# A change to a kernel

A Trainium2 kernel in raw Bass for eight cores. Each change is traced through the code before it is run; then its result is given, and at the end why.

## The inputs

From the reference program:

~~~python
D_MODEL = 2048
BATCH = 2
SEQ = 4096
DEPTH = 1
GLA_HEADS = 4
GLA_DK = D_MODEL // (2 * GLA_HEADS)
GLA_DV = D_MODEL // GLA_HEADS
GLA_RANK = 16
GLA_TAU = 16.0
GLA_CHUNK = 64
FOX_HEADS = 8
FOX_DH = 128
FOX_BLOCK = 128
D_FF = 5632
CONV_W = 3
PLE_DIM = 256
LN_EPS = 1e-5
RMS_EPS = 1e-6
ALPHA = (2 * DEPTH) ** 0.25
BETA = (8 * DEPTH) ** -0.25
GLA_QK = GLA_HEADS * GLA_DK
GLA_V = GLA_HEADS * GLA_DV
FOX_W = FOX_HEADS * FOX_DH
SPLITS = (GLA_QK, GLA_QK, GLA_V, GLA_V, GLA_RANK,
          FOX_W, FOX_W, FOX_W, FOX_HEADS,
          D_MODEL, D_MODEL)
N_IN = sum(SPLITS)
def setup_inputs(seed: int = 0) -> dict:
    key = jax.random.key(seed)
    ks = jax.random.split(key, 24)
    f32 = jnp.float32
    def nrm(k, shape, scale):
        return jax.random.normal(k, shape, f32) * scale
    L = DEPTH
    return {
        "x": nrm(ks[0], (BATCH, SEQ, D_MODEL), 1.0),
        "p": nrm(ks[1], (DEPTH, BATCH, SEQ, PLE_DIM), 1.0),
        "w_in": nrm(ks[2], (L, D_MODEL, N_IN), D_MODEL ** -0.5),
        "w_gla_lr": nrm(ks[3], (L, GLA_RANK, GLA_QK), GLA_RANK ** -0.5),
        "b_gla_lr": nrm(ks[4], (L, GLA_QK), 0.1),
        "gla_norm_g": 1.0 + nrm(ks[5], (L, GLA_DV), 0.02),
        "b_forget": jax.random.uniform(ks[6], (L, FOX_HEADS), f32, 1.0, 5.0),
        "w_branch_gla": nrm(ks[7], (L, GLA_V, D_MODEL), GLA_V ** -0.5),
        "w_branch_fox": nrm(ks[8], (L, FOX_W, D_MODEL), FOX_W ** -0.5),
        "w_out": nrm(ks[9], (L, D_MODEL, D_MODEL), BETA * D_MODEL ** -0.5),
        "ln1_g": 1.0 + nrm(ks[10], (L, D_MODEL), 0.02),
        "ln1_b": nrm(ks[11], (L, D_MODEL), 0.02),
        "w_gate": nrm(ks[12], (L, D_MODEL, D_FF), D_MODEL ** -0.5),
        "w_up": nrm(ks[13], (L, D_MODEL, D_FF), D_MODEL ** -0.5),
        "conv_w": nrm(ks[14], (L, CONV_W, D_FF), CONV_W ** -0.5),
        "conv_b": nrm(ks[15], (L, D_FF), 0.02),
        "w_down": nrm(ks[16], (L, D_FF, D_MODEL), BETA * D_FF ** -0.5),
        "ln2_g": 1.0 + nrm(ks[17], (L, D_MODEL), 0.02),
        "ln2_b": nrm(ks[18], (L, D_MODEL), 0.02),
        "w_ple_gate": nrm(ks[19], (L, D_MODEL, D_MODEL), D_MODEL ** -0.5),
        "w_ple_proj": nrm(ks[20], (L, PLE_DIM, D_MODEL), BETA * PLE_DIM ** -0.5),
    }
~~~

## The kernel

This version passes the check below. Parts that the changes do not touch are left out, as marked.

~~~python
import numpy as np
import concourse.bass as bass
import concourse.mybir as mybir
from concourse.bass_utils import run_bass_kernel_spmd
F32 = mybir.dt.float32
BF16 = mybir.dt.bfloat16
AF = mybir.ActivationFunctionType
ALU = mybir.AluOpType
D = 2048
S_LEN = 4096
NWIN = 4098
NOWN = 1026
# ... lines 13 to 19 left out
DC = 16
# ... lines 21 to 25 left out
C_GQ, C_GK, C_GV, C_GR, C_GLR = 0, 1024, 2048, 4096, 6144
C_FQ, C_FK, C_FV, C_FF, C_MA, C_MB = 6160, 7184, 8208, 9232, 9240, 11288
FOX_TILES = [(512 * k, 512) for k in range(6)] + [(OWN0 + 342 * k, 342) for k in range(3)]
NRT = OWN0 // 512
# ... lines 30 to 45 left out
    def up(self, name, *key, by=1):
        s = self.get(name)
        self.now[name] += by
        self.value[name, key] = self.now[name]
        return s, by
    def on(self, name, *key):
        return self.get(name), self.counted.get((name, key), 1)
# ... lines 53 to 58 left out
class Ring:
    def __init__(self, banks):
        self.banks, self.n, self.freed = banks, 0, {}
    def take(self):
        bank = self.banks[self.n % len(self.banks)]
        self.n += 1
        return bank, self.freed.pop(bank, None)
    def freed_by(self, bank, *signal):
        self.freed[bank] = signal
def emit(nc, F):
    def din(name, shape, dt=F32):
        return nc.dram_tensor(name, list(shape), dt, kind="ExternalInput").ap()
# ... lines 71 to 76 left out
    x512 = din("x512", [6, 128, DC * 512])
    x342 = din("x342", [3, 128, DC * 342])
    xr = din("xr", [NRT, 128, DC * 512])
    xtok = din("xtok", [NXC, 128, NPRE * 256])
    reset_own_d = din("reset_own", [128, NOWN])
    w_fox = din("w_fox", [4, 3, 128, DC * 256])
# ... lines 83 to 89 stand in the diff
    blr_d = din("blr", [128, 8])
    gn_d = din("gn", [128, 4])
    bf_d = din("bfor", [128, 8])
    w_bg = din("w_branch_gla", [DC, 128, D])
    w_bf = din("w_branch_fox", [DC, 128, 1024])
    w_out = din("w_out", [DC, 128, D])
# ... lines 96 to 109 left out
    def panel(tile, kc):
        return tile.rearrange("p (k n) -> p k n", k=kc)
    NA_BYTES = 212736
    arena = nc.alloc_sbuf_tensor("arena", [128, NA_BYTES // 4], F32)
    top = [0]
    def sb(shape, dt, at=None):
        n = 1
        for s_ in shape[1:]:
            n *= s_
        nbytes = n * (2 if dt == BF16 else 4)
        off = (top[0] if at is None else at) + 31
        off = off // 32 * 32
        assert off + nbytes <= NA_BYTES, (off, nbytes)
        top[0] = off + nbytes
        v = arena[0:shape[0], off // 4:(off + nbytes) // 4]
        if dt == BF16:
            v = v.bitcast(BF16)
        if len(shape) == 3:
            v = v.rearrange("p (a b) -> p a b", a=shape[1])
        elif len(shape) == 4:
            v = v.rearrange("p (a b c) -> p a b c", a=shape[1], b=shape[2])
        return v
    psum = nc.alloc_psum_tensor("psum", [128, 8 * 512], F32)[:, :]
    ps = [psum[:, 512 * i:512 * i + 512] for i in range(8)]
    pairs = [psum[:, 1024 * i:1024 * i + 1024].rearrange("p (a n) -> p a n", a=2) for i in range(2)]
    bank_of = {}
    ident = sb([128, 128], BF16)
# ... lines 137 to 145 left out
    nblr = sb([128, 8], F32)
# ... lines 147 to 151 left out
    wlr = sb([32, 1024], BF16)
    WG16 = sb([128, DC, 16], BF16)
    ones33 = sb([128, NBLK], F32)
    assert top[0] <= 12288
    C0, C1, CEPS_LN, CEPS_RMS = (cst[:, i:i + 1] for i in range(4))
    OFF_XT = 12288
    OFF_OFT = OFF_XT + 32832
    OFF_OGT = OFF_OFT + 16416
    OFF_LOCAL = OFF_OGT + 32832
    XT = sb([128, DC, NOWN], BF16, at=OFF_XT)
    OFT = sb([128, 8, NOWN], BF16, at=OFF_OFT)
    OGT = sb([128, 16, NOWN], BF16, at=OFF_OGT)
    XTF = [XT.rearrange("p a b -> p (a b)")[:, i * DC * 512:(i + 1) * DC * 512].rearrange("p (a b) -> p a b", a=DC)
           for i in range(2)]
    KT = [sb([128, 2, NWIN], BF16, at=OFF_OGT + 16392 * k) for k in range(2)]
    VA = [sb([128, NBLK, 2, 130], BF16, at=OFF_LOCAL if k == 0 else None) for k in range(2)]
    QT = [sb([128, 2, NOWN], BF16) for _ in range(2)]
# ... lines 169 to 178 left out
    TMP = [sb([128, 1026], F32) for _ in range(2)]
    OP = sb([128, 3, 130], F32)
    RD = sb([128, 4], F32)
    ON = [sb([128, 3, 128], BF16) for _ in range(2)]
    t8 = sb([128, 32], F32)
    OFF_WF = top[0]
# ... lines 185 to 201 stand in the diff
    KHt = sb([128, NQ, 256], BF16)
    Vh = sb([128, NQ, 512], BF16)
    Lb = [sb([128, NOWN], F32) for _ in range(2)]
    Bb = [sb([128, NOWN], F32) for _ in range(2)]
# ... lines 206 to 268 left out
    n_it = len(items)
# ... lines 270 to 282 left out
    def fox_groups(g):
        for ti, (t0, n) in enumerate(FOX_TILES):
            nb = len(tile_blks(t0, n))
            yield from (("k", ti, h) for h in range(2))
            yield from (("v", ti, tb) for tb in range(nb))
            if g == 0:
                yield "ff", ti, 0
            if t0 >= OWN0:
                yield from (("q", ti, h) for h in range(2))
# ... lines 292 to 297 stand in the diff
        alone = 6 if g == 1 else 0
        cols = [0] * alone + [256 if what == "v" else FOX_TILES[ti][1] for what, ti, k in todo[alone:]]
        done = 0
        def step(kk):
            yield ("att", kk)
            if kk == 2 and g >= 2:
                yield ("turn", g - 2)
        for j, p in enumerate(todo):
            if g == 0 and p == ("ff", 0, 0):
                yield ("consts",)
            for dc in range(DC):
                upto = (sum(cols[:j]) * DC + cols[j] * dc) * n_steps // (sum(cols) * DC) if sum(cols) else 0
                for kk in range(done, upto):
                    yield from step(kk)
                done = max(done, upto)
# ... lines 313 to 327 stand in the diff
    panel_end = {}
    for h in range(4):
# ... lines 330 to 333 left out
    for grp in range(2):
# ... lines 335 to 367 left out
    def barrier(e, me, k):
        e.drain().then_inc(*F.up("end_" + me, k))
        for other in ("pe", "act", "dve", "pool", "sp"):
            if other != me:
                e.wait_ge(*F.on("end_" + other, k))
    def pe_program(pe):
        ring = Ring([6, 7])
# ... lines 375 to 390 left out
        ring = Ring([0, 1, 2])
        turned = Ring([6, 7])
# ... lines 393 to 458 left out
        for h in range(4):
# ... lines 460 to 486 left out
            for half in range(2):
                w = WPG[bufno["r%d" % half, h]]
                pe.wait_ge(*F.on("wg_in%d" % bufno["r%d" % half, h], "r%d" % half, h))
                for v2 in range(2):
                    for ai, (a, n) in enumerate(tiles3):
# ... lines 492 to 494 left out
                        step = vc * 3 + ai
# ... lines 496 to 500 left out
        ring = Ring([0, 1, 2, 3, 4, 5])
        ring.n = (max(bank_of["gr", 3, 3, 2], 0) + 1) % 6
        ring.freed = pending | {3: ("gla_dve", "os", 3, NQ - 1), 4: ("gla_dve", "state", 3, NQ - 2, 0), 5: ("gla_dve", "state", 3, NQ - 2, 1)}
# ... lines 504 to 521 left out
        ring = Ring(list(range(8)))
# ... lines 523 to 539 left out
        def up(grp, fl, ai):
            w, (a, n) = wp4(("up", grp, fl), DC), ttiles(NREAL)[ai]
            if ai == 0:
                panel_ready(("up", grp, fl))
            project(("up", grp, fl, ai), ("out_up", grp, fl, ai), 128, n, lambda dc: w[:, dc, :],
                    lambda dc: X1b[:, dc, HALO + a:HALO + a + n], DC)
        for grp in range(2):
            first = 0
            if grp == 0:
# ... lines 549 to 558 left out
                first = 2
# ... lines 560 to 589 left out
        for k, (dch, ai) in enumerate(ple_order):
            if k >= 4:
                ple_proj(dch, ai)
            ple_gate(dch, ai)
            if k == 0:
                pe_sums(pe, ring, 2, 1, SACC2[:, 512:1024], QACC2[:, 512:1024], "ln_dve")
# ... lines 596 to 601 stand in the diff
                    pe_fox_project(pe, project, ring, g, *args)
                elif what == "cum":
                    pe.wait_ge(*F.on("lf", 8))
                    for k, m in enumerate((tri, ones)):
                        pe.matmul(ps[k][:, 0:NBLK * 8], lhsT=m, rhs=LF.rearrange("p b h -> p (b h)"), start=True, stop=True).then_inc(
# ... lines 607 to 612 stand in the diff
                    pe_fox_attend(pe, slots, g - 1, args[0])
    def pe_fox_project(pe, project, ring, g, what, ti, k, part):
        t0, n = FOX_TILES[ti]
        (xb, X), (wk, wv, wq) = fox_x(g, ti), WF[g % 2]
# ... lines 617 to 650 left out
    def pe_fox_attend(pe, slots, g, kk):
        K, V, Q = KT[g % 2], VA[g % 2], QT[g % 2]
# ... lines 653 to 680 left out
        if kk >= 2:
# ... lines 682 to 684 left out
            first, last = it == first_it[kind, h, t], it == last_it[kind, h, t]
# ... lines 686 to 706 left out
            m.then_inc(*F.up("pv", g, it))
# ... lines 708 to 710 left out
    def pe_fox_turn(pe, slots, g, h, t):
        slot, busy = slots.take()
# ... lines 713 to 716 left out
        for i in range(3):
            m = pe.transpose(pairs[slot][:, 0, i * 57:i * 57 + 57].bitcast(BF16), ON[(h * 3 + t) % 2][0:QB, i, :], ident[0:QB, 0:QB])
        m.then_inc(*F.up("grp", "ot", g, h, t))
# ... lines 720 to 771 stand in the diff
            pe.wait_ge(*F.on("xk_in%d" % (xc % 3), xc))
            for k in range(4):
                bank, busy = ring.take()
# ... lines 775 to 777 left out
                for b in range(NPRE):
                    m = pe.matmul(ps[bank], lhsT=XK[xc % 3][:, b, k // 2 * 128:k // 2 * 128 + 128], rhs=KH[:, b, k % 2 * 512:k % 2 * 512 + 512],
                                  start=(b == 0), stop=(b == NPRE - 1))
                m.then_inc(*F.up("pre_pe", "pm", xc, k))
# ... lines 782 to 787 stand in the diff
            bank_of["ln", which, what, ai] = bank
            if busy:
                pe.wait_ge(*F.on(*busy))
            pe.wait_ge(*F.on(by, what + "acc", which, ai, down_last[-1] if which == 2 and ai else DC - 1))
# ... lines 792 to 794 left out
    def act_program(act):
        for g in range(5):
            for what, *args in fox_order(g):
                if what == "proj":
                    if args[3] == DC - 1:
                        act_fox_project(act, g, *args[:3])
                elif what == "consts":
# ... lines 802 to 807 stand in the diff
            act.wait_ge(*F.on("grp", "glr", ai))
            if ai == 0:
                act.wait_ge(*F.on("glr0"))
            act.copy(out=GLR[0:16, a:a + n], in_=ps[bank_of["glr", ai]][0:16, 0:n]).then_inc(*F.up("gla_act", "glr", ai))
# ... lines 812 to 814 left out
        for h in range(4):
# ... lines 816 to 819 left out
            for tb in range(NQ):
                if tb in (1, 4) and h < 3:
                    act_decays(act, h + 1, tb // 4)
                if tb % 2:
                    act.wait_ge(*F.on("grp", "gv", h, 1, tb))
                    act.copy(out=Vh[0:QB, tb, 256:512], in_=ps[bank_of["gv", h, 1, tb]][0:QB, 0:256]).then_inc(*F.up("gla_act", "v", h, 1, tb))
# ... lines 826 to 828 left out
                act.copy(out=KHt[0:QB, tb, :], in_=ps[bank_of["kt", h, tb]][0:QB, 0:128].bitcast(BF16)).then_inc(*F.up("gla_act", "kt", h, tb))
            act_state(act, h, 0)
            for vc in range(4):
                for ai, (a, n) in enumerate(tiles3):
                    step = vc * 3 + ai
# ... lines 834 to 836 left out
                    act.activation(out=SG[:, vc, a:a + n], in_=ps[bank_of["gr", h, vc, ai]][:, 0:n], func=AF.Silu, scale=1.0,
                                   bias=C0).then_inc(*F.up("gla_act", "sg", h, vc, ai))
# ... lines 839 to 873 left out
        for grp in range(2):
# ... lines 875 to 901 left out
        for k, (dch, ai) in enumerate(ple_order):
            act.wait_ge(*F.on("ln_act", "x2", ai, dch))
            act.activation(out=R2[:, dch, ai * 512:ai * 512 + 512], in_=R2[:, dch, ai * 512:ai * 512 + 512], func=AF.Identity,
                           scale=ln2g[:, dch:dch + 1], bias=ln2b[:, dch:dch + 1]).then_inc(*F.up("ln_act", "x2f", k))
# ... lines 906 to 963 left out
    def act_softplus(act, h):
        for kc in range(2):
            for ai, (a, n) in enumerate(tiles3):
# ... lines 967 to 969 left out
                act.activation(out=Lb[kc][:, a:a + n], in_=ps[bank_of["z", h, kc, ai]][:, 0:n], func=AF.Exp, scale=-1.0,
                               bias=nblr[:, h * 2 + kc:h * 2 + kc + 1]).then_inc(*F.up("gla_act", "z", h, kc, ai))
            act.wait_ge(*F.on("gla_act", "z", h, kc, 2))
            act.activation(out=Lb[kc], in_=Lb[kc], func=AF.Ln, scale=1.0, bias=C1).then_inc(*F.up("gla_act", "lsp", h, kc))
    def act_decays(act, h, kc):
        act.wait_ge(*F.on("gla_dve", "bcum", h, kc))
        act.activation(out=EBL[:, h % 2, kc, 0:NQ], in_=Bb[kc].rearrange("p (b t) -> p b t", t=QB)[:, :, QB - 1], func=AF.Exp,
                       scale=-1.0 / 16, bias=C0).then_inc(*F.up("gla_act", "ebl", h, kc))
# ... lines 978 to 980 left out
    def act_state(act, h, tb):
# ... lines 982 to 990 left out
        act.copy(out=Sbf[tb % 2], in_=Sst).then_inc(*F.up("gla_act", "sbf", h, tb))
    def act_squares(act, h, tb):
# ... lines 993 to 995 left out
        act.activation(out=JUNK[0:QB], in_=OS[0:QB, tb, :], func=AF.Square, scale=1.0, bias=C0[0:QB], accum_out=SS[0:QB, tb:tb + 1]).then_inc(
            *F.up("gla_act", "ss", h, tb))
    def act_norm_out(act, h):
        act.wait_ge(*F.on("gla_act", "ss", h, NQ - 1))
        act.activation(out=RS[0:QB, 0:NQ], in_=SS[0:QB, 0:NQ], func=AF.Ln, scale=1.0 / 512, bias=CEPS_RMS[0:QB]).then_inc(*F.up("gla_act", "lnss", h))
        act.wait_ge(*F.on("gla_act", "lnss", h))
        act.activation(out=RS[0:QB, 0:NQ], in_=RS[0:QB, 0:NQ], func=AF.Exp, scale=-0.5, bias=C0[0:QB]).then_inc(*F.up("gla_act", "rs", h))
        act.wait_ge(*F.on("gla_act", "rs", h))
        for tb in range(NQ):
            if tb >= 2:
                act.wait_ge(*F.on("gla_pe", "t", h, tb - 2))
# ... lines 1007 to 1036 stand in the diff
        act.wait_ge(*F.on("ln_act", "lnvar", which, ai))
        act.activation(out=RS, in_=RS, func=AF.Exp, scale=-0.5, bias=C0).then_inc(*F.up("ln_act", "rstd", which, ai))
    def act_affine1(act, ai, dch):
        a, n = ttiles(NOWN)[ai]
        act.wait_ge(*F.on("ln_dve", "xn", 1, ai, dch))
        act.activation(out=X1b[:, dch, a:a + n], in_=R1[:, dch, a:a + n], func=AF.Identity, scale=ln1g[:, dch:dch + 1],
                       bias=ln1b[:, dch:dch + 1]).then_inc(*F.up("ln_act", "x1", ai, dch))
    def act_affine2(act, ai, dch):
        act.wait_ge(*F.on("ln_dve", "xn", 2, ai, dch))
        act.activation(out=X2b[:, dch, HALO + ai * 512:HALO + ai * 512 + 512], in_=R2[:, dch, ai * 512:ai * 512 + 512], func=AF.Identity,
                       scale=ln2g[:, dch:dch + 1], bias=ln2b[:, dch:dch + 1]).then_inc(*F.up("ln_act", "x2", ai, dch))
    def dve_program(dve):
        dve.memset(wlr[:], 0.0).then_inc(*F.up("wlr0"))
        dve.memset(ones[:], 1.0)
        dve.memset(ones33[:], 1.0)
        for i, v in enumerate((0.0, 1.0, 1e-5, 1e-6)):
# ... lines 1053 to 1058 stand in the diff
                dve.memset(VA[g % 2][:, :, :, 128:130], 1.0).then_inc(*F.up("va1", g))
            for what, *args in fox_order(g):
                if what == "proj":
                    if args[3] == DC - 1:
                        dve_fox_project(dve, g, *args[:3])
                elif what == "cum":
                    dve_fox_sums(dve)
                elif what == "consts":
                    dve.wait_ge(*F.on("consts_sp"))
                    dve.tensor_scalar(out=nblr[:], in0=nblr[:], scalar1=-1.0, scalar2=None, op0=ALU.mult)
# ... lines 1069 to 1079 stand in the diff
            for kc in range(2):
                for ai, (a, n) in enumerate(tiles3):
                    step = kc * 6 + ai * 2
                    dve.wait_ge(*F.on("grp", "gk", h, kc, ai))
                    dve.wait_ge(*F.on("gla_act", "en", h, kc))
                    if step == 0 and h:
                        dve.wait_ge(*F.on("gla_pe", "a", h - 1, NQ - 1))
                    dve.tensor_tensor(out=KNT[:, kc, a:a + n], in0=ps[bank_of["gk", h, kc, ai]][:, 0:n], in1=Lb[kc][:, a:a + n], op=ALU.mult).then_inc(
# ... lines 1088 to 1094 left out
                    dve.scalar_tensor_tensor(out=QPT[:, kc, a:a + n], in0=ps[bank_of["gq", h, kc, ai]][:, 0:n], scalar=256.0 ** -0.5,
                                             in1=Bb[kc][:, a:a + n], op0=ALU.mult, op1=ALU.mult).then_inc(*F.up("gla_dve", "qhat", h, kc, ai))
# ... lines 1097 to 1179 left out
        for grp in range(2):
# ... lines 1181 to 1212 left out
                    dve.tensor_tensor(out=HB[:, fl, a:a + n], in0=ps[bank_of["up", grp, fl, ai]][:, 0:n], in1=GE[:, a:a + n], op=ALU.mult).then_inc(
                        *F.up("out_up", grp, fl, ai))
# ... lines 1215 to 1247 left out
        for k, (dch, ai) in enumerate(ple_order):
# ... lines 1249 to 1254 left out
            dve.tensor_tensor(out=YO[k % 4], in0=ps[bank_of["pp", dch, ai]], in1=SGT[k % 2], op=ALU.mult).then_inc(*F.up("out_pp", k))
            dve.wait_ge(*F.on("out_pp", k))
            dve.wait_ge(*F.on("ln_act", "x2f", k))
            dve.tensor_tensor(out=YO[k % 4], in0=YO[k % 4], in1=R2[:, dch, ai * 512:ai * 512 + 512], op=ALU.add).then_inc(*F.up("yo", k))
            if k == 0:
                dve_stats(dve, 2, 1, 512, MU2, RS2)
        barrier(dve, "dve", 6)
    def dve_sums(dve, h, kc):
# ... lines 1263 to 1265 left out
        dve.tensor_tensor_scan(out=Bb[kc], data0=reset_own, data1=Lb[kc], initial=0.0, op0=ALU.mult, op1=ALU.add).then_inc(
# ... lines 1267 to 1273 left out
    def dve_gated(dve, h, tb):
        dve.wait_ge(*F.on("gla_pe", "t", h, tb))
        dve.wait_ge(*F.on("gla_act", "sg", h, 3, 2))
        for vc in range(4):
            dve.scalar_tensor_tensor(out=OGT[:, h * 4 + vc, tb * QB:(tb + 1) * QB], in0=ps[bank_of["t", h, tb]][:, vc * 57:vc * 57 + 57].bitcast(BF16),
# ... lines 1279 to 1320 stand in the diff
            b0, nb = tile_blks(t0, n)[0], len(tile_blks(t0, n))
            rows = blk(b0)[1]
# ... lines 1323 to 1325 left out
            dve.tensor_tensor(out=t8[0:rows, 0:nb * 8].rearrange("p (b h) -> p b h", b=nb),
                              in0=ps[bank_of["ff", g, ti, k]][0:rows, 0:nb * 8].rearrange("p (b h) -> p b h", b=nb),
                              in1=bfor[0:rows].unsqueeze(1).broadcast_to([rows, nb, 8]), op=ALU.add).then_inc(*F.up("out_ff", ti))
# ... lines 1329 to 1367 left out
        if kk in (0, 20):
# ... lines 1369 to 1451 left out
    def pool_program(pool):
        def fox_tile(g, ti, q):
            xb, X = fox_x(g, ti)
            src = panel(x512[ti] if ti < 6 else x342[ti - 6], DC)
            pool.dma_start(out=X[:, 4 * q:4 * q + 4, :], in_=src[:, 4 * q:4 * q + 4, :]).then_inc(*F.up("x_in%d%d" % (xb, q), g, ti, by=16))
        def fox_weights(g, k):
            pool.dma_start(out=WF[g % 2][k], in_=panel(w_fox[g, k], DC)).then_inc(*F.up("w%s_in%d" % ("kvq"[k], g % 2), g, by=16))
        for q in range(4):
            fox_tile(0, 0, q)
            pool.dma_start(out=WF[0][0][:, 4 * q:4 * q + 4, :], in_=panel(w_fox[0, 0], DC)[:, 4 * q:4 * q + 4, :]).then_inc(
                *F.up("wk0_in%d" % q, by=16))
        fox_weights(0, 1)
        pool.dma_start(out=WFF, in_=panel(w_ff, DC)).then_inc(*F.up("wff_in", by=16))
        pool.dma_start(out=ident[:], in_=ident_d).then_inc(*F.up("consts_pool", 0, by=16))
        pool.dma_start(out=trib[:], in_=tri_d).then_inc(*F.up("consts_pool", 1, by=16))
        pool.wait_ge(*F.on("wlr0"))
        pool.dma_start(out=wlr[0:16, :], in_=w_lr).then_inc(*F.up("consts_pool", 2, by=16))
        for g in range(4):
            for ti in range(len(FOX_TILES)):
                if (g, ti) == (0, 2):
                    pool.wait_ge(*F.on("consts_pool", 2))
                    barrier(pool, "pool", 0)
                if g or ti:
                    if g * 9 + ti >= 2:
                        pool.wait_ge(*F.on("grp", *x_last[(g, ti - 2) if ti >= 2 else (g - 1, ti + 7)]))
# ... lines 1477 to 1479 left out
                    fox_weights(0, 2)
                if g == 0 and ti >= 7:
# ... lines 1482 to 1505 stand in the diff
            elif xc >= 3:
                pool.wait_ge(*F.on("pre_pe", "pm", xc - 3, 3))
            pool.dma_start(out=XK[xc % 3], in_=xtok[xc].rearrange("p (b n) -> p b n", b=NPRE)).then_inc(*F.up("xk_in%d" % (xc % 3), xc, by=16))
            if xc == 5:
                for g in range(4):
                    pool.dma_start(out=XT[:, 4 * g:4 * g + 4, :], in_=xT_v[:, 4 * g:4 * g + 4, OWN0:NWIN]).then_inc(*F.up("xt_in%d" % g, by=16))
        for i, p in enumerate(gla_panels):
            what, h = p
            if i >= 4:
                pool.wait_ge(*F.on("grp", *panel_end[gla_panels[i - 4]]))
# ... lines 1516 to 1522 stand in the diff
            for k, (src, kc) in enumerate(((w_ma, DC), (w_mb, DC), (w_bg, DC), (w_bf, 8))):
                if dch >= 2:
                    pool.wait_ge(*F.on("grp", "m%d" % k, dch - 2, 2))
                elif k == 0:
                    pool.wait_ge(*F.on("grp", *(("gr", 3, 3, 2) if dch else ("s0", 3, 1, 1))))
                pool.dma_start(out=WM[dch % 2][k], in_=panel(src[dch], kc)).then_inc(*F.up("wm_in%d%d" % (dch % 2, k), dch, by=16))
            if dch == 1:
                pool.wait_ge(*F.on("gla_dve", "og", 3, NQ - 1, 3))
            if 2 <= dch < N_BESIDE + 2:
                pool.dma_start(out=WO[dch - 2], in_=w_out[dch - 2]).then_inc(*F.up("wo_in%d" % (dch - 2), dch - 2, by=16))
        barrier(pool, "pool", 3)
        for dch in range(N_BESIDE, DC):
            pool.dma_start(out=WO[dch], in_=w_out[dch]).then_inc(*F.up("wo_in%d" % dch, dch, by=16))
        def mlp_panel(i):
# ... lines 1537 to 1543 left out
            pool.dma_start(out=wp4(p, kc), in_=panel(src, kc)).then_inc(*F.up("wf_in%d" % (i % 4), *p, by=16))
# ... lines 1545 to 1578 left out
    def sp_program(sp):
        small = ((tri, tri_d), (kmask, kmask_d), (halo, halo_d), (nblr, blr_d), (gn, gn_d), (bfor, bf_d),
# ... lines 1581 to 1599 left out
    for program, engine in for_engines:
# ... lines 1601 to 1608 left out
def kernel(x, p, w_in, w_gla_lr, b_gla_lr, gla_norm_g, b_forget, w_branch_gla, w_branch_fox, w_out,
# ... lines 1610 to 1615 left out
    def tiles(w, n):
        w = np.asarray(w, f)
        r, c = w.shape
        return np.ascontiguousarray(w.reshape(r // 128, 128, c // n, n).transpose(2, 1, 0, 3).reshape(c // n, 128, r // 128 * n))
    wi = np.asarray(w_in, f)[0]
    wd = np.asarray(w_down, f)[0]
    shared = {
        "ident": np.eye(128, dtype=f),
        "tri": np.ascontiguousarray(np.triu(np.ones((128, 128), f))),
        "reset_own": np.ascontiguousarray(np.tile((np.arange(NOWN) % QB != 0).astype(f)[None, :], (128, 1))),
# ... lines 1626 to 1632 stand in the diff
        "w_gla_lr": np.ascontiguousarray(np.asarray(w_gla_lr, f)[0]),
        "blr": pc(np.asarray(b_gla_lr)[0], 8),
        "gn": pc(np.asarray(gla_norm_g)[0], 4),
        "bfor": np.ascontiguousarray(np.tile(np.asarray(b_forget, f)[0][None, :], (128, 1))),
        "w_branch_gla": tiles(np.asarray(w_branch_gla, f)[0], 128),
        "w_branch_fox": tiles(np.asarray(w_branch_fox, f)[0], 128),
# ... lines 1639 to 1667 left out
        m["xr"] = np.stack([tiles(back[512 * t:512 * t + 512].T, 512)[0] for t in range(NRT)])
# ... lines 1669 to 1681 left out
~~~

## The check

Each version is built for the chip and then run in the instruction-level simulator with its race detector on. The run must end, and the outputs must be finite and agree with the reference within bounds. A version can fail by a data race, a semaphore race, a deadlock, NaN or inf, wrong values, a read of memory that it has not written, or a refusal by the build. The simulator fills memory that was never written with NaN and refuses most reads of bytes that still belong to an earlier tile.

## Change 1, to the kernel above

~~~diff
--- before.py
+++ after.py
@@ -83,7 +83,7 @@
     w_ff = din("w_ff", [128, DC * 8])
     w_glr = din("w_glr", [128, DC * 16])
     w_gla = {"k": din("w_gk", [4, 128, DC * 256]), "q": din("w_gq", [4, 128, DC * 256]),
-             "K": din("w_gkk", [128, DC * 1024]), "v": din("w_gv", [8, 128, DC * 256]), "r": din("w_gr", [8, 128, DC * 256])}
+             "K": din("w_gkk", [8, 128, DC * 128]), "v": din("w_gv", [8, 128, DC * 256]), "r": din("w_gr", [8, 128, DC * 256])}
     w_ma = din("w_ma", [DC, 128, D])
     w_mb = din("w_mb", [DC, 128, D])
     w_lr = din("w_gla_lr", [16, 1024])
@@ -185,17 +185,18 @@
     WF = [[sb([128, DC, 256], BF16) for _ in range(3)] for _ in range(2)]
     assert top[0] <= NA_BYTES
     MT = [sb([128, DC, 256], BF16, at=OFF_OGT + h * 8208) for h in range(4)]
-    CP = [sb([128, 513], F32, at=OFF_OGT + c * 2080) for c in range(8)]
+    CPA = sb([128, 8 * 513], F32, at=OFF_OGT)
+    CP = [CPA[:, c * 513:(c + 1) * 513] for c in range(8)]
     KH = sb([128, NPRE, 1024], BF16, at=OFF_LOCAL)
     XK = [sb([128, NPRE, 256], BF16)]
-    GLRP = [sb([32, 512], BF16) for _ in range(2)]
+    OFF_WGK = OFF_WF
+    WGK = [sb([128, DC, 128], BF16, at=OFF_WGK + 4096 * c) for c in range(8)]
+    GLRP = [sb([32, 512], BF16, at=NA_BYTES - 8192 if k == 0 else None) for k in range(2)]
     LP = [sb([128, 512], F32) for _ in range(2)]
     KHF = [sb([128, 512], BF16) for _ in range(2)]
-    OFF_WGK = top[0]
-    assert OFF_WGK >= OFF_WF
-    WGK = sb([128, DC, 1024], BF16)
+    assert top[0] <= NA_BYTES
     XK += [sb([128, NPRE, 256], BF16, at=OFF_WGK + 12288 * k) for k in range(2)]
-    OFF_PANELS = OFF_WGK + 8192
+    OFF_PANELS = OFF_WGK + 9920
     KNT = sb([128, 2, NOWN], BF16, at=OFF_LOCAL)
     QPT = sb([128, 2, NOWN], BF16)
     KHT = sb([128, 2, NOWN], BF16)
@@ -292,6 +293,8 @@
     def fox_x(g, ti):
         k, n = (g * 9 + ti) % 2, FOX_TILES[ti][1]
         return k, XTF[k].rearrange("p a b -> p (a b)")[:, 0:DC * n].rearrange("p (a b) -> p a b", a=DC)
+    steps = [(t, c) for t in range(NRT) for c in range(8)]
+    PT = 16
     def fox_order(g):
         todo = list(fox_groups(g)) if g < 4 else []
         n_steps = n_it + 2 if g else 0
@@ -313,15 +316,35 @@
                 yield ("proj", *p, dc)
             if g == 1 and j == 0:
                 yield ("cum",)
+        if g == 4:
+            yield ("pglr", 0)
+            yield ("pz", 0)
+            for i in range(PT):
+                for dc in range(DC):
+                    upto = (i * DC + dc) * n_steps // (PT * DC)
+                    for kk in range(done, upto):
+                        yield from step(kk)
+                    done = upto
+                    if dc == 3 and i:
+                        yield ("pt", i - 1)
+                    if dc == 4:
+                        yield ("pdec", i)
+                    if dc == 8 and i + 1 < PT:
+                        yield ("pz", i + 1)
+                    if dc == 12 and i % 8 == 6 and i + 2 < PT:
+                        yield ("pglr", i // 8 + 1)
+                    yield ("pk", i, dc)
+                yield ("khf", i)
         for kk in range(done, n_steps):
             yield from step(kk)
+        if g == 4:
+            yield ("pt", PT - 1)
     def fox_by(g, what, ti, k):
         return "act" if k % 2 == 0 else "dve"
     x_last = {}
     for g in range(4):
         for p in fox_groups(g):
             x_last[g, p[1]] = (p[0], g, p[1], p[2])
-    steps = [(t, c) for t in range(NRT) for c in range(8)]
     tiles3 = ttiles(NOWN)
     gla_panels = [(what, h) for h in range(4) for what in ("k", "q", "v0", "v1", "r0", "r1")]
     bufno = {p: i % 4 for i, p in enumerate(gla_panels)}
@@ -596,6 +619,7 @@
         barrier(pe, "pe", 6)
     def pe_fox(pe, project, ring):
         slots = Ring([0, 1])
+        first, second = Ring([6]), Ring([7])
         for g in range(5):
             for what, *args in fox_order(g):
                 if what == "proj":
@@ -607,6 +631,18 @@
                             *F.up("grp", "cum", k))
                 elif what == "consts":
                     barrier(pe, "pe", 0)
+                elif what == "pglr":
+                    pe_pre_glr(pe, second, args[0])
+                elif what == "pz":
+                    pe_pre_z(pe, second, args[0])
+                elif what == "pk":
+                    pe_pre_k(pe, first, *args)
+                elif what == "pt":
+                    pe_pre_turn(pe, second, args[0])
+                elif what == "khf":
+                    pass
+                elif what == "pdec":
+                    pass
                 elif what == "turn":
                     pe_fox_turn(pe, slots, args[0], 1, 2)
                 else:
@@ -720,52 +756,19 @@
         slots.freed_by(slot, "att_dve", "oft", g, h * 3 + t)
     def pe_prefix(pe):
         small, big, turned = Ring([0, 1]), Ring([2, 3, 4, 5]), Ring([6, 7])
-        pe.wait_ge(*F.on("wg16_in"))
         lag = 3
-        for i in range(len(steps) + lag):
+        for i in range(PT, len(steps) + lag):
             if i < len(steps):
                 t, c = steps[i]
-                X = XTF[t % 2]
-                for t2 in [0] if i == 0 else [t + 1] if c == 6 and t + 1 < NRT else []:
-                    bank, busy = small.take()
-                    bank_of["pglr", t2] = bank
-                    if busy:
-                        pe.wait_ge(*F.on(*busy))
-                    for dc in range(DC):
-                        if dc % 4 == 0:
-                            pe.wait_ge(*F.on("xr_in%d%d" % (t2 % 2, dc // 4), t2))
-                        m = pe.matmul(ps[bank][0:16, :], lhsT=WG16[:, dc, :], rhs=XTF[t2 % 2][:, dc, :], start=(dc == 0), stop=(dc == DC - 1))
-                    m.then_inc(*F.up("pre_pe", "pglr", t2))
-                    small.freed_by(bank, "pre_act", "pglr", t2)
-                bank, busy = small.take()
-                bank_of["pz", i] = bank
-                if busy:
-                    pe.wait_ge(*F.on(*busy))
-                if c == 0:
-                    pe.wait_ge(*F.on("pre_act", "pglr", t))
-                pe.matmul(ps[bank], lhsT=wlr[:, c * 128:c * 128 + 128], rhs=GLRP[t % 2], start=True, stop=True).then_inc(*F.up("pre_pe", "pz", i))
-                small.freed_by(bank, "pre_act", "pz", i)
-                bank, busy = big.take()
-                bank_of["pk", i] = bank
-                if busy:
-                    pe.wait_ge(*F.on(*busy))
-                if i == 0:
-                    pe.wait_ge(*F.on("wgk_in"))
+                if c == 6 and t + 1 < NRT:
+                    pe_pre_glr(pe, small, t + 1)
+                elif i == PT:
+                    pe_pre_glr(pe, small, t)
+                pe_pre_z(pe, small, i)
                 for dc in range(DC):
-                    m = pe.matmul(ps[bank], lhsT=WGK[:, dc, c * 128:c * 128 + 128], rhs=X[:, dc, :], start=(dc == 0), stop=(dc == DC - 1))
-                m.then_inc(*F.up("pre_pe", "pk", i))
-                big.freed_by(bank, "pre_dve", "khf", i)
-            if i >= lag:
-                k = i - lag
-                bank, busy = turned.take()
-                bank_of["pt", k] = bank
-                if busy:
-                    pe.wait_ge(*F.on(*busy))
-                pe.wait_ge(*F.on("pre_dve", "khf", k))
-                for b in range(4):
-                    m = pe.transpose(ps[bank][:, b * 64:b * 64 + 64].bitcast(BF16), KHF[k % 2][:, b * 128:b * 128 + 128], ident)
-                m.then_inc(*F.up("pre_pe", "pt", k))
-                turned.freed_by(bank, "pre_dve", "kh", k)
+                    pe_pre_k(pe, big, i, dc)
+            if i >= PT + lag:
+                pe_pre_turn(pe, turned, i - lag)
         ring = Ring(list(range(8)))
         pe.wait_ge(*F.on("pre_dve", "kh", len(steps) - 1))
         for xc in range(NXC):
@@ -782,6 +785,55 @@
                 ring.freed_by(bank, *(("pre_act", "mt_act") if k % 2 else ("pre_dve", "mt_dve")), xc, k)
         pe.wait_ge(*F.on("pre_act", "mt_act", NXC - 1, 3))
         pe.wait_ge(*F.on("pre_dve", "mt_dve", NXC - 1, 2))
+    def pe_pre_glr(pe, ring, t):
+        bank, busy = ring.take()
+        bank_of["pglr", t] = bank
+        if busy:
+            pe.wait_ge(*F.on(*busy))
+        if t == 0:
+            pe.wait_ge(*F.on("wg16_in"))
+        for dc in range(DC):
+            if dc % 4 == 0:
+                pe.wait_ge(*F.on("xr_in%d%d" % (t % 2, dc // 4), t))
+            m = pe.matmul(ps[bank][0:16, :], lhsT=WG16[:, dc, :], rhs=XTF[t % 2][:, dc, :], start=(dc == 0), stop=(dc == DC - 1))
+        m.then_inc(*F.up("pre_pe", "pglr", t))
+        ring.freed_by(bank, "pre_act", "pglr", t)
+    def pe_pre_z(pe, ring, i):
+        t, c = steps[i]
+        bank, busy = ring.take()
+        bank_of["pz", i] = bank
+        if busy:
+            pe.wait_ge(*F.on(*busy))
+        if c == 0:
+            pe.wait_ge(*F.on("pre_act", "pglr", t))
+        pe.matmul(ps[bank], lhsT=wlr[:, c * 128:c * 128 + 128], rhs=GLRP[t % 2], start=True, stop=True).then_inc(*F.up("pre_pe", "pz", i))
+        ring.freed_by(bank, "pre_act", "pz", i)
+    def pe_pre_k(pe, ring, i, dc):
+        t, c = steps[i]
+        if dc == 0:
+            bank, busy = ring.take()
+            bank_of["pk", i] = bank
+            if busy:
+                pe.wait_ge(*F.on(*busy))
+            if i == 0:
+                pe.wait_ge(*F.on("wgk_first"))
+            if i == 6:
+                pe.wait_ge(*F.on("wgk_last"))
+        bank = bank_of["pk", i]
+        m = pe.matmul(ps[bank], lhsT=WGK[c][:, dc, :], rhs=XTF[t % 2][:, dc, :], start=(dc == 0), stop=(dc == DC - 1))
+        if dc == DC - 1:
+            m.then_inc(*F.up("pre_pe", "pk", i))
+            ring.freed_by(bank, "pre_dve", "khf", i)
+    def pe_pre_turn(pe, ring, k):
+        bank, busy = ring.take()
+        bank_of["pt", k] = bank
+        if busy:
+            pe.wait_ge(*F.on(*busy))
+        pe.wait_ge(*F.on("pre_dve", "khf", k))
+        for b in range(4):
+            m = pe.transpose(ps[bank][:, b * 64:b * 64 + 64].bitcast(BF16), KHF[k % 2][:, b * 128:b * 128 + 128], ident)
+        m.then_inc(*F.up("pre_pe", "pt", k))
+        ring.freed_by(bank, "pre_dve", "kh", k)
     def pe_sums(pe, ring, which, ai, sums, squares, q_by):
         for what, src, by in (("s", sums, "ln_dve"), ("q", squares, q_by)):
             bank, busy = ring.take()
@@ -802,6 +854,12 @@
                     barrier(act, "act", 0)
                 elif what == "att":
                     act_fox_attend(act, g - 1, args[0])
+                elif what == "pglr":
+                    act_pre_glr(act, args[0])
+                elif what == "pz":
+                    act_pre_z(act, args[0])
+                elif what == "pdec":
+                    act_pre_decay(act, args[0])
         barrier(act, "act", 1)
         act_prefix(act)
         for ai, (a, n) in enumerate(tiles3):
@@ -1007,30 +1065,38 @@
             act.activation(out=ON16[tb % 2][0:QB], in_=OS[0:QB, tb, :], func=AF.Identity, scale=RS[0:QB, tb:tb + 1],
                            bias=C0[0:QB]).then_inc(*F.up("gla_act", "on", h, tb))
     def act_prefix(act):
-        for i in range(len(steps) + 1):
+        for i in range(PT, len(steps) + 1):
             if i < len(steps):
                 t, c = steps[i]
-                for t2 in [0] if i == 0 else [t + 1] if c == 7 and t + 1 < NRT else []:
-                    act.wait_ge(*F.on("pre_pe", "pglr", t2))
-                    if t2 < 2:
-                        act.wait_ge(*F.on("pre_dve", "glrp0", t2))
-                    act.copy(out=GLRP[t2 % 2][0:16, :], in_=ps[bank_of["pglr", t2]][0:16, :]).then_inc(*F.up("pre_act", "pglr", t2))
-                act.wait_ge(*F.on("pre_pe", "pz", i))
-                if i >= 2:
-                    act.wait_ge(*F.on("pre_dve", "khf", i - 2))
-                act.activation(out=LP[i % 2], in_=ps[bank_of["pz", i]], func=AF.Exp, scale=-1.0, bias=nblr[:, c:c + 1]).then_inc(*F.up("pre_act", "pz", i))
-                act.wait_ge(*F.on("pre_act", "pz", i))
-                act.activation(out=LP[i % 2], in_=LP[i % 2], func=AF.Ln, scale=1.0, bias=C1).then_inc(*F.up("pre_act", "plsp", i))
-            if i >= 1:
-                k = i - 1
-                act.wait_ge(*F.on("pre_dve", "pcum", k))
-                act.activation(out=LP[k % 2], in_=CP[steps[k][1]][:, 0:512], func=AF.Exp, scale=-1.0 / 16, bias=C0).then_inc(*F.up("pre_act", "pdec", k))
+                if i == PT:
+                    act_pre_glr(act, t)
+                if c == 7 and t + 1 < NRT:
+                    act_pre_glr(act, t + 1)
+                act_pre_z(act, i)
+            if i >= PT + 1:
+                act_pre_decay(act, i - 1)
         for xc in range(NXC):
             for k in (1, 3):
                 act.wait_ge(*F.on("pre_pe", "pm", xc, k))
                 for h in (2, 3):
                     act.copy(out=MT[h][:, xc * 2 + k // 2, :], in_=ps[bank_of["m", xc, k]][:, (h - 2) * 256:(h - 1) * 256]).then_inc(
                         *F.up("pre_act", "mt_act", xc, k))
+    def act_pre_glr(act, t):
+        act.wait_ge(*F.on("pre_pe", "pglr", t))
+        if t < 2:
+            act.wait_ge(*F.on("pre_dve", "glrp0", t))
+        act.copy(out=GLRP[t % 2][0:16, :], in_=ps[bank_of["pglr", t]][0:16, :]).then_inc(*F.up("pre_act", "pglr", t))
+    def act_pre_z(act, i):
+        t, c = steps[i]
+        act.wait_ge(*F.on("pre_pe", "pz", i))
+        if i >= 2:
+            act.wait_ge(*F.on("pre_dve", "khf", i - 2))
+        act.activation(out=LP[i % 2], in_=ps[bank_of["pz", i]], func=AF.Exp, scale=-1.0, bias=nblr[:, c:c + 1]).then_inc(*F.up("pre_act", "pz", i))
+        act.wait_ge(*F.on("pre_act", "pz", i))
+        act.activation(out=LP[i % 2], in_=LP[i % 2], func=AF.Ln, scale=1.0, bias=C1).then_inc(*F.up("pre_act", "plsp", i))
+    def act_pre_decay(act, k):
+        act.wait_ge(*F.on("pre_dve", "pcum", k))
+        act.activation(out=LP[k % 2], in_=CP[steps[k][1]][:, 0:512], func=AF.Exp, scale=-1.0 / 16, bias=C0).then_inc(*F.up("pre_act", "pdec", k))
     def act_rstd(act, which, ai, RS):
         act.wait_ge(*F.on("ln_dve", "var", which, ai))
         act.activation(out=RS, in_=RS, func=AF.Ln, scale=1.0, bias=CEPS_LN).then_inc(*F.up("ln_act", "lnvar", which, ai))
@@ -1053,6 +1119,8 @@
             dve.memset(cst[:, i:i + 1], v)
         dve.memset(LF, 0.0).then_inc(*F.up("lf0"))
         for g in range(5):
+            if g == 4:
+                dve_pre_begin(dve)
             if g < 4:
                 if g >= 2:
                     dve.wait_ge(*F.on("pv", g - 2, n_it - 1))
@@ -1069,11 +1137,17 @@
                     barrier(dve, "dve", 0)
                 elif what == "turn":
                     dve_fox_turned(dve, args[0], 1, 2)
-                else:
+                elif what == "pz":
+                    dve_pre_sums(dve, args[0])
+                elif what == "khf":
+                    dve_pre_decayed(dve, args[0])
+                elif what == "pt":
+                    dve_pre_turned(dve, args[0])
+                elif what == "att":
                     dve_fox_attend(dve, g - 1, args[0])
         barrier(dve, "dve", 1)
+        dve_prefix(dve)
         dve.memset(GLR, 0.0).then_inc(*F.up("glr0"))
-        dve_prefix(dve)
         for kc in range(2):
             dve_sums(dve, 0, kc)
         for h in range(4):
@@ -1279,42 +1353,49 @@
                                      scalar=gn[:, vc:vc + 1], in1=SG[:, vc, tb * QB:(tb + 1) * QB], op0=ALU.mult, op1=ALU.mult).then_inc(
                                          *F.up("gla_dve", "og", h, tb, vc))
     def dve_prefix(dve):
-        for k in range(2):
-            dve.memset(GLRP[k], 0.0).then_inc(*F.up("pre_dve", "glrp0", k))
-        for c in range(8):
-            dve.memset(CP[c][:, 512:513], 0.0).then_inc(*F.up("pre_dve", "cp0", c))
-        for i in range(len(steps) + 4):
+        for i in range(PT, len(steps) + 4):
             if i < len(steps):
-                t, c = steps[i]
-                if t:
-                    dve.wait_ge(*F.on("pre_dve", "pcum", i - 8))
-                    dve.wait_ge(*F.on("pre_act", "pdec", i - 8))
-                else:
-                    dve.wait_ge(*F.on("pre_dve", "cp0", c))
-                dve.tensor_copy(out=CP[c][:, 0:1], in_=CP[c][:, 512:513]).then_inc(*F.up("pre_dve", "pfront", i))
-                dve.wait_ge(*F.on("pre_act", "plsp", i))
-                dve.wait_ge(*F.on("pre_dve", "pfront", i))
-                dve.tensor_tensor_scan(out=CP[c][:, 1:513], data0=C1.broadcast_to([128, 512]), data1=LP[i % 2], initial=CP[c][:, 0:1],
-                                       op0=ALU.mult, op1=ALU.add).then_inc(*F.up("pre_dve", "pcum", i))
-            if 1 <= i <= len(steps):
-                k = i - 1
-                dve.wait_ge(*F.on("pre_act", "pdec", k))
-                dve.wait_ge(*F.on("pre_pe", "pk", k))
-                if k >= 2:
-                    dve.wait_ge(*F.on("pre_pe", "pt", k - 2))
-                dve.tensor_tensor(out=KHF[k % 2], in0=ps[bank_of["pk", k]], in1=LP[k % 2], op=ALU.mult).then_inc(*F.up("pre_dve", "khf", k))
-            if i >= 4:
-                k = i - 4
-                t, c = steps[k]
-                dve.wait_ge(*F.on("pre_pe", "pt", k))
-                dve.tensor_copy(out=KH[:, t * 4:t * 4 + 4, c * 128:c * 128 + 128],
-                                in_=ps[bank_of["pt", k]][:, 0:256].bitcast(BF16).rearrange("p (b f) -> p b f", b=4)).then_inc(*F.up("pre_dve", "kh", k))
+                dve_pre_sums(dve, i)
+            if PT + 1 <= i <= len(steps):
+                dve_pre_decayed(dve, i - 1)
+            if i >= PT + 4:
+                dve_pre_turned(dve, i - 4)
         for xc in range(NXC):
             for k in (0, 2):
                 dve.wait_ge(*F.on("pre_pe", "pm", xc, k))
                 for h in (0, 1):
                     dve.tensor_copy(out=MT[h][:, xc * 2 + k // 2, :], in_=ps[bank_of["m", xc, k]][:, h * 256:(h + 1) * 256]).then_inc(
                         *F.up("pre_dve", "mt_dve", xc, k))
+    def dve_pre_begin(dve):
+        dve.wait_ge(*F.on("grp", "q", 3, 8, 1))
+        for k in range(2):
+            dve.memset(GLRP[k], 0.0).then_inc(*F.up("pre_dve", "glrp0", k))
+        dve.wait_ge(*F.on("pv", 2, n_it - 1))
+        for c in range(8):
+            dve.memset(CP[c][:, 512:513], 0.0).then_inc(*F.up("pre_dve", "cp0", c))
+    def dve_pre_sums(dve, i):
+        t, c = steps[i]
+        if t:
+            dve.wait_ge(*F.on("pre_dve", "pcum", i - 8))
+            dve.wait_ge(*F.on("pre_act", "pdec", i - 8))
+        else:
+            dve.wait_ge(*F.on("pre_dve", "cp0", c))
+        dve.tensor_copy(out=CP[c][:, 0:1], in_=CP[c][:, 512:513]).then_inc(*F.up("pre_dve", "pfront", i))
+        dve.wait_ge(*F.on("pre_act", "plsp", i))
+        dve.wait_ge(*F.on("pre_dve", "pfront", i))
+        dve.tensor_tensor_scan(out=CP[c][:, 1:513], data0=C1.broadcast_to([128, 512]), data1=LP[i % 2], initial=CP[c][:, 0:1],
+                               op0=ALU.mult, op1=ALU.add).then_inc(*F.up("pre_dve", "pcum", i))
+    def dve_pre_decayed(dve, k):
+        dve.wait_ge(*F.on("pre_act", "pdec", k))
+        dve.wait_ge(*F.on("pre_pe", "pk", k))
+        if k >= 2:
+            dve.wait_ge(*F.on("pre_pe", "pt", k - 2))
+        dve.tensor_tensor(out=KHF[k % 2], in0=ps[bank_of["pk", k]], in1=LP[k % 2], op=ALU.mult).then_inc(*F.up("pre_dve", "khf", k))
+    def dve_pre_turned(dve, k):
+        t, c = steps[k]
+        dve.wait_ge(*F.on("pre_pe", "pt", k))
+        dve.tensor_copy(out=KH[:, t * 4:t * 4 + 4, c * 128:c * 128 + 128],
+                        in_=ps[bank_of["pt", k]][:, 0:256].bitcast(BF16).rearrange("p (b f) -> p b f", b=4)).then_inc(*F.up("pre_dve", "kh", k))
     def dve_fox_project(dve, g, what, ti, k):
         t0, n = FOX_TILES[ti]
         if what == "ff":
@@ -1482,24 +1563,31 @@
                     fox_weights(1, ti - 7)
                 if g == 1 and ti == 2:
                     fox_weights(1, 2)
+                if g == 3 and ti == 4:
+                    pool.wait_ge(*F.on("grp", "q", 2, 8, 1))
+                    pool.dma_start(out=WG16, in_=panel(w_glr, DC)).then_inc(*F.up("wg16_in", by=16))
+                    for c in range(6):
+                        pool.dma_start(out=WGK[c], in_=panel(w_gla["K"][c], DC)).then_inc(*F.up("wgk_first", by=16))
                 if g in (1, 2) and ti == 4:
                     pool.wait_ge(*F.on("grp", "q", g - 1, 8, 1))
                     for k in range(3):
                         fox_weights(g + 1, k)
-        pool.dma_start(out=WG16, in_=panel(w_glr, DC)).then_inc(*F.up("wg16_in", by=16))
-        for t in range(2):
-            pool.wait_ge(*F.on("grp", *x_last[3, 7 + t]))
-            for g in range(4):
-                pool.dma_start(out=XTF[t][:, 4 * g:4 * g + 4, :], in_=panel(xr[t], DC)[:, 4 * g:4 * g + 4, :]).then_inc(
-                    *F.up("xr_in%d%d" % (t % 2, g), t, by=16))
-            if t == 1:
-                pool.dma_start(out=WGK, in_=panel(w_gla["K"], DC)).then_inc(*F.up("wgk_in", by=16))
-        barrier(pool, "pool", 1)
-        for t in range(2, NRT):
-            pool.wait_ge(*F.on("pre_pe", "pk", t * 8 - 9))
+        def rest_tile(t):
             for g in range(4):
                 pool.dma_start(out=XTF[t % 2][:, 4 * g:4 * g + 4, :], in_=panel(xr[t], DC)[:, 4 * g:4 * g + 4, :]).then_inc(
                     *F.up("xr_in%d%d" % (t % 2, g), t, by=16))
+        pool.wait_ge(*F.on("grp", *x_last[3, 7]))
+        rest_tile(0)
+        pool.wait_ge(*F.on("grp", "k", 3, 8, 1))
+        for c in (6, 7):
+            pool.dma_start(out=WGK[c], in_=panel(w_gla["K"][c], DC)).then_inc(*F.up("wgk_last", by=16))
+        pool.wait_ge(*F.on("grp", *x_last[3, 8]))
+        rest_tile(1)
+        for t in range(2, NRT):
+            if t == 2 + PT // 8:
+                barrier(pool, "pool", 1)
+            pool.wait_ge(*F.on("pre_pe", "pk", t * 8 - 9))
+            rest_tile(t)
         for xc in range(NXC):
             if 1 <= xc < 3:
                 pool.wait_ge(*F.on("pre_pe", "pk", len(steps) - 1))
@@ -1516,7 +1604,7 @@
             elif i >= 2:
                 pool.wait_ge(*F.on("pre_pe", "pm", NXC - 1, 3))
             else:
-                pool.wait_ge(*F.on("pre_pe", "pk", len(steps) - 1))
+                pool.wait_ge(*F.on("pre_dve", "kh", len(steps) - 1))
             tile = w_gla[what[0]][h * 2 + int(what[1]) if what[1:] else h]
             pool.dma_start(out=WPG[i % 4], in_=panel(tile, DC)).then_inc(*F.up("wg_in%d" % (i % 4), *p, by=16))
         for dch in range(DC):
@@ -1626,7 +1714,7 @@
         "w_fox": np.ascontiguousarray(np.stack([tiles(wi[:, c:c + 1024], 256) for c in (C_FK, C_FV, C_FQ)], 1)),
         "w_ff": tiles(wi[:, C_FF:C_FF + 8], 8)[0],
         "w_glr": tiles(wi[:, C_GLR:C_GLR + 16], 16)[0],
-        "w_gkk": tiles(wi[:, C_GK:C_GK + 1024], 1024)[0],
+        "w_gkk": tiles(wi[:, C_GK:C_GK + 1024], 128),
         "w_gk": tiles(wi[:, C_GK:C_GK + 1024], 256), "w_gq": tiles(wi[:, C_GQ:C_GQ + 1024], 256),
         "w_gv": tiles(wi[:, C_GV:C_GV + D], 256), "w_gr": tiles(wi[:, C_GR:C_GR + D], 256),
         "w_ma": tiles(wi[:, C_MA:C_MA + D], 128), "w_mb": tiles(wi[:, C_MB:C_MB + D], 128),
~~~

### Trace

1. Hunks in order.
- `w_gkk` becomes `[8, 128, DC*128]`, matching the host's `tiles(..., 128)`.
- Layout: `CPA` at OFF_OGT; `WGK` is eight 4096-byte tiles from `OFF_WF`; `GLRP`, `LP`, `KHF` at `NA_BYTES - 8192`; `OFF_PANELS = OFF_WGK + 9920`.
- `fox_order(4)` gains `pglr`, `pz`, `pdec`, `pk`, `khf`, `pt` for 16 steps.
- PE: rings `[6]` and `[7]` beside attention. ACT and DVE dispatch the same events. `dve_pre_begin` runs before g = 4; the `GLR` memset moves after `dve_prefix`.
- Pool: earlier loads of `WG16`, `WGK`, `xr`; barrier 1 moves; the panel wait becomes `kh`.

2. Layout. `WF` is six tiles of 16*256*2 = 8192 bytes, 49152 in all, ending at or below 212736. The tail: `GLRP` 2*1024, `LP` 2*2048, `KHF` 2*1024 gives 8192 from 204544 (a multiple of 32: 6392*32), ending exactly at 212736. `WGK` spans OFF_WF to OFF_WF+32768, which is `WF[0]` (24576) plus `WF[1][0]` (8192). Known sizes below: OFF_XT 12288, OFF_OFT 45120, OFF_OGT 61536, OFF_LOCAL 94368. `VA` and later are partly left out, so OFF_WF is bounded only by OFF_WF+49152 <= 212736, i.e. 163584. If OFF_WF lies near that bound, the tail covers the last 8192 bytes, `WF[1][2]`, the q weights of g = 3. `dve_pre_begin` waits `("grp","q",3,8,1)`, the last group reading them. If OFF_WF is lower, the tail is still inside or above `WF[1]`, clear of `WGK` when OFF_WF+32768 <= 204544, which the bound guarantees.

3. `WGK[0..5]` occupy `WF[0]`, 24576 bytes. Their loads wait `("grp","q",2,8,1)`, the final group of g = 2, whose weights are `WF[0]`. PE matmuls complete in program order, so all k and v reads of g = 2 are finished. `WGK[6,7]` occupy `WF[1][0]`, k weights of g = 3; the load waits `("grp","k",3,8,1)`. Does g = 3 still load anything into `WF[0]`? `fox_weights(g+1,k)` runs only for g in (1, 2), filling g = 2 and 3. It does not.

4. `WG16` sits in the constants area, below 12288. Its load has no earlier reader. `wgk_first` counts six DMAs of 16 and `on` returns the final value of that key, presumably 96, since `up` accumulates under one key and `value[name,key]` is overwritten. PE waits for the total at i = 0, so every intermediate count is unobserved. `wgk_last` totals 32 and is awaited at i = 6; step 7 follows on the same queue.

5. KH and `XK[0]`: `KH` starts at OFF_LOCAL, which is `VA[0]`. During g = 4 attention processes group 3, using index 3 % 2 = 1: `KT[1]`, `VA[1]`, `QT[1]`. `KH` is NPRE*2048 bytes; NPRE's value is left out, but NRT*4 = NPRE blocks, with NRT = OWN0//512 = 3072//512 = 6, so NPRE = 24 and KH is 49152 bytes. `VA[0]` is NBLK*520; NBLK is 33, giving 17160 bytes. So `KH` from 94368 reaches 143520, over `VA[0]` (to 111528), `VA[1]` (from 111552 to 128712), and `QT` (4104 each: 128736 to 136944).
Question: which KH bytes does the overlapped part write? `dve_pre_turned(k)` writes `KH[:, t*4:t*4+4, c*128...]` with t = 0, 1 for k < 16. Blocks 0 to 7 are 8*2048 = 16384 bytes, 94368 to 110752. That is below 111528, inside `VA[0]` alone. `VA[0]` was last read by group 2, and `dve_pre_begin` waits `("pv",2,n_it-1)`. PT = 16 fits exactly.

6. `CPA` at OFF_OGT: 8*513*4 = 16416 bytes. `KT[0]` is at OFF_OGT with 2*4098*2 = 16392 bytes; `KT[1]` is at OFF_OGT+16392 rounded up to 32. 61536 + 16392 = 77928; 77928/32 = 2435.25, so `sb` rounds it to 2436*32 = 77952. `CPA` ends at 61536 + 16416 = 77952. No overlap with `KT[1]`; it touches exactly. `KT[0]` is last read by group 2, covered by the same `pv` wait, since scores precede pv.

7. `XTF`: 16384 bytes each at OFF_XT. `rest_tile(0)` writes XTF[0] after `x_last[3,7]`: (27+7)%2 = 0, so tile 7 used `XTF[0]`; tile 8 used `XTF[1]`. Correct parity. For t = 2, Pool waits `("pre_pe","pk",7)`, the last reader of tile 0. Is `pglr(0)` earlier on PE? Yes. t = 3 waits `pk` 15, after barrier 1 starts at t = 4 only, since 2 + 16//8 = 4. So tile 3 needs step 15 in the g = 4 stretch, before PE's barrier 1. Tile 2's load waits pk 7, also before it. No cycle there. Tile 4 waits pk 23, after barrier. PE's prefix: at i = 16, t = 2, c = 0, `elif i == PT` runs `pe_pre_glr(2)`, loaded.

8. Events in `fox_order(4)`: `pglr` 1 is issued at `i % 8 == 6`, i = 6 (i//8+1 = 1, at dc 12). At i = 14, i+2 = 16 is not < 16. `pz(i+1)` at dc 8 of i = 7 needs pglr 1. The `GLRP[1]` write on ACT occurs at pglr(1), before pz(7) on PE (i = 6's dc 8 gives pz(7), earlier). GLRP[1] has no t = -1 reader. GLRP[0] rewritten by `act_pre_glr(2)` after all pz of tile 0; ACT has waited them.

9. Bank 7 order on one-slot ring: pglr0, pz0, then per i: pt(i-1) at dc 3, pz(i+1) at dc 8. pz0 waits ACT's `pglr` 0; pt(i-1) waits ACT's `pz` i; pz(i+1) waits DVE's `kh` i-1. DVE order: pz i sums, then in step i: pt i-1 (dc 3), pz i+1 (dc 8), khf i. ACT order: `pdec` i at dc 4, `pz` i+1 at dc 8.
Question: does `pz(i+1)` on ACT wait `khf` i-1, ahead on DVE? Yes, emitted at the end of step i-1. `pt(i-1)` on PE waits `khf` i-1, needing pk i-1 and pdec i-1, both earlier. DVE's `pz` i+1 waits `plsp` i+1, from ACT after `pdec` i, needing `pcum` i, earlier on DVE. At i = 6, pglr 1 takes bank 7 waiting ACT's pz 7, already queued. No cycle, attention events keep the common order. `khf(0)` writes `KHF[0]`; khf 2 waits pt 0.

10. Bank 6: `pk(i+1)` waits `khf` i, which needs `pdec` i and pk i. PE emits it at dc 0 of the next step. Other users of banks 6 and 7: the attention slots in g = 4 are `Ring([0,1])` pairs, banks 0 to 3, and attention's PV accumulators are in left-out lines. `proj` ring is `Ring([6,7])`, idle in g = 4.
Is its last evacuation awaited? The fresh rings start with no busy signal. Bank 6 first: `pk(0,0)`; bank 7 first: `pglr(0)`. The last projections of g = 3, ("q",8,0) and ("q",8,1), occupied these banks, evacuated by ACT (k even) and DVE (k odd). `pglr(0)` waits only `wg16_in` and `xr_in0*`, neither implying evacuation; `xr_in00` follows x_last[3,7].

11. Test transitively. `x_last[3,8]` is PE completion only. `pz(0)` waits `("pre_act","pglr",0)`, and ACT first waits `glrp0` from DVE, so ACT and DVE evacuations precede pz 0 and `pk(0)`. But `pglr(0)` itself in bank 7 is before that. Group parity: g = 3 takes per tile 2 k, nb v, 2 q; the previous occupant of bank 7 is one of the last two. PE passes `wg16_in` (early) and `xr_in0x`, 0 loaded after tile 7, possibly during tile 8. Between q(3,8,1) and `pglr(0)` there may be attention steps: `n_steps = n_it+2` are spread over g = 3, then the loop `for kk in range(done, n_steps)` finishes the remaining ones before g = 4. The `upto` at the last dc falls short of n_steps, so at least one attention step comes after the last projection of g = 3 on PE. It waits on attention signals at kk, with ACT's exps.

12. Does that step order the evacuation? ACT runs projection evacuation at the last dc, then its attention step. PE at steps kk >= 2 issues PV for it = kk-2, needing ACT's exp of earlier items, emitted perhaps before the evacuation. The final step, kk = n_it+1, runs PV of n_it-1, whose exp is on ACT at kk about n_it-1 or n_it. With sum(cols)*DC columns, the last group has 342 and n_steps unknown (n_it left out), so how many trailing steps fall inside the last group is left open. A DVE evacuation of q(3,8,1) is not implied by ACT's exp.
The race is then on the bank with k = 1's or k = 0's occupant. Does the change's author add a wait? `first, second = Ring([6]), Ring([7])` carry no `freed`, whereas the older code's rings after barrier 1 were protected by the barrier.

13. Which bank 7 occupant: `ring.n` counts takes from g = 0 on; per g without ff, tiles 0-5 have 2+4 = 6 each, the final three 2+nb+2, all g alike except ff. With nb for 342 columns being 3 or 4, parity is uncertain, but either occupant, ACT- or DVE-evacuated, lacks a wait on the PE path to `pglr(0)`; ACT's FIFO could cover an ACT occupant through a later exp, not a DVE one. The DVE attention work awaited through the slots could cover it if a left-out line does so.

14. Weighing. Space, aliasing and event order close by arithmetic. The risky access is `pglr(0)`'s first write to bank 7 right after q(3,8,*). Attention at g = 4 index 0 precedes nothing for it. The left-out `pe_fox_attend` lines and what follows in `pe_fox_project` could order it. The printed lines show no closing wait, so a data race in bank 7 is forecast, with the left-out lines keeping a pass possible.

Verdict before the run: it fails with a data race (chance of passing: 42 in 100).

### Result

The version failed with a data race.

~~~text
PsumBankConflict: PSUM bank conflict (core 0): PE WRITE(psum) and the earlier Activation READ(psum) both use PSUM bank 7, partitions 0-31, and nothing orders them: the earlier instruction is Activation instruction #392 and engine PE is only synchronized with Activation instructions through #391.
Prior Instruction I-25513 : ACT TensorCopy out=[dt.bfloat16@arena_set+67116:[[106368, 128], [1, 342]]] in=[dt.float32@psum_set+3584:[[4096, 128], [1, 342]]]  update:S[out_q_act]++1
Current Instruction I-7430 :  PE Matmult out=[dt.float32@psum_set+3584:[[4096, 16], [1, 512]]] in=[dt.bfloat16@arena_set+6144:[[106368, 128], [1, 512]], dt.bfloat16@arena_set+4576:[[106368, 128], [1, 16]]] start_tensor_calc=True stop_tensor_calc=False tile_size=(128, 32) tile_position=(0, 0) 
~~~

## Trying a fix

Steps 10 to 13 found it. ACT's `out_q_act` copy reads PSUM bank 7 over 342 columns, a last-tile query group; PE's 16-row Matmult reading `WG16` is `pglr` 0. PE is known to have seen ACT only through #391, and the copy is #392. `Ring([6])` and `Ring([7])` start with empty `freed`; they need the projection ring's pending signals for both banks.

~~~diff
--- before.py
+++ after.py
@@ -621,4 +621,5 @@
         slots = Ring([0, 1])
         first, second = Ring([6]), Ring([7])
+        first.freed = second.freed = ring.freed
         for g in range(5):
             for what, *args in fox_order(g):
~~~

`take` on bank 7 now pops the signal of the last query evacuation, so `pglr` 0 waits for it, and `pk` 0 does the same on bank 6. Both copies precede the g = 4 events on their engines, so no cycle arises. The shared dictionary has distinct bank keys. The risks are that a left-out line keeps the projection signals elsewhere than in `ring.freed`, or that a later aliasing fault was hidden; a pass is favoured. Chance of passing: 83 in 100.

The patched version passed the check.

The pass confirms that the missing order was the `pglr` 0 wait, and that the left-out lines do fill `ring.freed`, a point the try could only assume; the patched version was not run on a chip. It cures the fault and keeps the overlap. The cause's "pending signals for both banks" is too wide: bank 6 needed none, because `pz` 0 already waits for ACT's `pglr` 0, which waits for DVE's `glrp0`. The signal that `take` pops on bank 7 is that of ACT's copy of `("q", 8, 0)`; the last query evacuation of all, `("q", 8, 1)`, belongs to bank 6.

## Why change 1 failed

A fresh ring knows nothing of its banks' earlier users. Before the change, barrier 1 stood between the projections and the prefix and supplied this order.

On a chip one harm comes where the two accesses overlap in time: the Trainium skill's PSUM page says that two engines on one bank and quadrant at once raise `PSUM_COLLISION`, with readers mostly getting wrong data. The rule comes from the code and that page.

The trace in hindsight. The forecast before the change was run was right. Steps 10 and 11 decided it.

Step 5 is false in "128736 to 136944": `sb` rounds `QT[1]` up to 132864, so it ends at 136968. The message's element 67116 is byte 134232, which is column 684 of `QT[1]`.

Step 8 is false in "occurs at pglr(1), before pz(7) on PE": `pz(7)` is issued at dc 8, ahead of `pglr(1)` at dc 12. Step 9's "pt(i-1) waits ACT's `pz` i" does not hold at i = 7, where the previous user of bank 7 is `pglr` 1.

Step 11's "per tile 2 k, nb v, 2 q" holds only for tiles 6 to 8, since the others have no q. Step 13 is false in "parity is uncertain": four groups alike plus nine `ff` slots make an odd total whatever nb is. The last slot is therefore in bank 6, and the ACT-evacuated `("q", 8, 0)` before it holds bank 7.

Steps 12 and 13 left open whether later attention waits cover an ACT occupant; the result shows that they do not. Steps 4 and 14 rested on left-out lines.

To carry over. When work moves ahead of a barrier onto PSUM banks that another ring was using, check that the first write to each bank is ordered after that bank's last evacuation, by its own wait or through waits that come before it. Count the slots to find which engine performs that evacuation.
